# A change to a kernel

A Trainium2 kernel in raw Bass. Each change is traced through the code before it is run; then its result is given, and at the end why.

## The inputs

From the reference program:

~~~python
D_MODEL = 1024
BATCH = 1
SEQ = 256
DEPTH = 2
N_MIXERS = 3
CHUNK = 128
Q_BLOCK = 128
NORM_EPS = 1e-6
MEM_TOKENS = 256
MEM_HEADS = 4
MEM_HEAD_DIM = 128
MEM_WIDTH = MEM_HEADS * MEM_HEAD_DIM
GM_GROUPS = 8
GM_GROUP_DIM = 128
GM_WIDTH = GM_GROUPS * GM_GROUP_DIM
MLA_HEADS = 8
MLA_NOPE = 128
MLA_ROPE = 64
MLA_V = 128
MLA_Q_LORA = 768
MLA_KV_LORA = 256
ROPE_THETA = 10000.0
ML_HEADS = 4
ML_DV = 256
ML_DK = 128
CONV_K = 4
FF_DENSE = 2816
N_EXPERTS = 8
TOP_K = 2
FF_EXPERT = 1792
kernel_name = 'hybrid_gmlp_mla_mlstm_memory_moe_trunk'
~~~

The reference program's inputs, by name, type and shape:

~~~text
x: float32 [1, 256, 1024]
mem: float32 [1, 256, 1024]
positions: int32 [1, 256]
attn_norm: float32 [2, 1024]
mem_norm: float32 [2, 1024]
w_mem_kv: float32 [2, 1024, 1024]
ffn_norm: float32 [2, 1024]
final_norm: float32 [1024]
gm_w_in: float32 [1, 1024, 2560]
gm_v_norm: float32 [1, 1024]
gm_w_s: float32 [1, 8, 128, 128]
gm_b_s: float32 [1, 8, 128]
gm_w_out: float32 [1, 1536, 1024]
mla_w_in: float32 [1, 1024, 1600]
mla_q_norm: float32 [1, 768]
mla_w_uq: float32 [1, 768, 1536]
mla_kv_norm: float32 [1, 256]
mla_w_ukv: float32 [1, 256, 2048]
mla_w_out: float32 [1, 1536, 1024]
ml_w_in: float32 [0, 1024, 3592]
ml_conv_w: float32 [0, 4, 1024]
ml_conv_b: float32 [0, 1024]
ml_gate_b: float32 [0, 8]
ml_h_norm: float32 [0, 1024]
ml_w_out: float32 [0, 1536, 1024]
ff_w_gate: float32 [1, 1024, 2816]
ff_w_up: float32 [1, 1024, 2816]
ff_w_down: float32 [1, 2816, 1024]
moe_w_router: float32 [1, 1024, 8]
moe_b_router: float32 [1, 8]
moe_w_gate: float32 [1, 8, 1024, 1792]
moe_w_up: float32 [1, 8, 1024, 1792]
moe_w_down: float32 [1, 8, 1792, 1024]
~~~

## The kernel

This version passes the check below. Parts that the changes do not touch are left out, as marked.

~~~python
import numpy as np
import concourse.bass as bass
from concourse import mybir
from contextlib import ExitStack
F32 = mybir.dt.float32
F32R = mybir.dt.float32r
I32 = mybir.dt.int32
ALU = mybir.AluOpType
ACT = mybir.ActivationFunctionType
AX = mybir.AxisListType
P = 128
D = 1024
SEQ = 256
NT = SEQ // P
KD = D // P
MH = 4
MEMW = MH * P
GM = 1024
NG = GM // P
HEADS = 8
NOPE, ROPE = 128, 64
QK = NOPE + ROPE
QL, KVL = 768, 256
FF = 2816
FHALF = FF // 2
FB = FHALF // P
FCH = FHALF // 4
E = 8
FE = 1792
EB = FE // P
ECH = FE // 2
EN = ECH // 2
EPS = 1e-6
MEM_SCALE = float(P) ** -0.5
MLA_SCALE = float(QK) ** -0.5
NEG = -1e30
# ... lines 37 to 42 stand in the diff
def two_pi_parts():
    parts, rest = [], TWO_PI
# ... lines 45 to 50 left out
def build(nc, x, mem, positions, attn_norm, mem_norm, w_mem_kv, ffn_norm, final_norm,
# ... lines 52 to 58 left out
    def add(w, k0, k, c0, n):
        units.append((rows(w, k0, k, c0, n), k, n))
        return len(units) - 1
    def add_wide(w, c0):
        return [add(w, 0, 4, c0, 512), add(w, 4, 4, c0, 512)]
# ... lines 64 to 69 left out
    U_Q0 = [add(w, 0, KD, 2 * GM + c, 256) for c in (0, 256)]
    U_K0, U_V0 = add_kv(0)
    U_GV = [add_wide(w, GM + c) for c in (0, 512)]
    U_GU = [add_wide(w, c) for c in (0, 512)]
    U_O0 = add_out(gm_w_out[0])
    U_FF = []
    for h in range(2):
        gu = [(add(ff_w_gate[0], 0, KD, h * FHALF + c * FCH, FCH),
               add(ff_w_up[0], 0, KD, h * FHALF + c * FCH, FCH)) for c in range(4)]
# ... lines 79 to 87 stand in the diff
    U_OUT = (U_O0, U_O1)
    U_MOE = len(units)
# ... lines 90 to 93 left out
    def numbered(*jobs):
        first, n = {}, 0
        for name, count in jobs:
# ... lines 97 to 113 stand in the diff
    A_MOE = A_OF["experts"]
    T_OF = numbered(("x0", 4), ("mem0", 4), ("ws", 2), ("att0", 8), ("u", 4), ("fn0", 4),
                    ("fh0", 6), ("fh1", 6), ("mem1", 4), ("x1", 4), ("c", 4), ("att1", 7), ("rope", 3),
                    ("att1 last", 1), ("lat", 12), ("fn1", 4), ("experts", 0))
    T_X = [T_OF["x0"], T_OF["x1"]]
    T_MEM = [T_OF["mem0"], T_OF["mem1"]]
    T_WS, T_U = T_OF["ws"], T_OF["u"]
    T_FN = [T_OF["fn0"], T_OF["fn1"]]
    T_FH = [T_OF["fh0"], T_OF["fh1"]]
    T_C, T_ROPE = T_OF["c"], T_OF["rope"]
    T_MOE = T_OF["experts"]
    S_MEM = [0, 4]
    S_LAT = 8
    S_MOE = 14
    XN_OF = numbered(("x0", 4), ("mem0", 2), ("fn0", 4), ("mem1", 2), ("x1", 4), ("fn1", 4), ("final", NT))
    N_MEM, N_X, N_FN, N_CQ, N_CKV, N_FINAL = (0, 3), (1, 4), (2, 7), 5, 6, 8
    MEM_GROUPS = [(t, (2 * i, 2 * i + 1), SEQ) for t in range(NT) for i in range(2)]
# ... lines 131 to 139 left out
        def t_out(self, g):
            return self.t0 + 2 * g + 2 if g < self.n - 1 else self.last_out
    ctx = ExitStack()
    with ctx:
        def sb(name, shape, dt=F32):
            return ctx.enter_context(nc.sbuf_tensor(name, shape, dt))
        def sem(name):
            return ctx.enter_context(nc.semaphore(name))
# ... lines 148 to 161 left out
        kr = sb("kr", [P, 2, NT, P])
        kraw = sb("kraw", [P, NT, ROPE])
# ... lines 164 to 173 left out
        ssum = sb("ssum", [P, 9, 2])
        rstd = sb("rstd", [P, 9, 2])
# ... lines 176 to 183 left out
        wr = sb("wr", [P, KD, E])
# ... lines 185 to 192 left out
        A = [[ctx.enter_context(nc.psum_tensor(f"A{p}{t}", [P, 512], F32)) for t in range(2)]
             for p in range(2)]
        T = [ctx.enter_context(nc.psum_tensor(f"T{b}", [P, 512], F32)) for b in range(2)]
        S = [ctx.enter_context(nc.psum_tensor(f"S{b}", [P, 512], F32)) for b in range(2)]
        raw_full = [sem(f"raw_full{i}") for i in range(RAW)]
        hi_done = sem("hi_done")
        lo_done = sem("lo_done")
        used = sem("used")
        t_done, s_done = sem("t_done"), sem("s_done")
        mixed_done, route_mm, scat_done = sem("mixed_done"), sem("route_mm"), sem("scat_done")
# ... lines 203 to 209 stand in the diff
        consts = sem("consts")
        ssum_done = sem("ssum_done")
        rstd_done = sem("rstd_done")
        pool_step = sem("pool_step")
        xn_done = sem("xn_done")
        vss_done, vrs_done, vn_done = sem("vss_done"), sem("vrs_done"), sem("vn_done")
        max_done = sem("max_done")
        exp_done = sem("exp_done")
        prob_done = sem("prob_done")
        rope_ang, rope_cs, rope_done = sem("rope_ang"), sem("rope_cs"), sem("rope_done")
        kr_copied = sem("kr_copied")
        c_ready = sem("c_ready")
        rt_exp_in, rt_exp = sem("rt_exp_in"), sem("rt_exp")
        mask_done, route_done, moe_const = sem("mask_done"), sem("route_done"), sem("moe_const")
        sel_done = sem("sel_done")
# ... lines 225 to 230 left out
        xTv = [a[:, :].rearrange("p (k s) -> p k s", s=SEQ) for a in xT]
        wkv = [a[:, 0:FB * SEQ].rearrange("p (k s) -> p k s", s=SEQ) for a in wk]
# ... lines 233 to 236 left out
        xn = R1[:, :].rearrange("p (t d) -> p t d", t=NT)
        gu = xn
        lat = xn
        memt = R2[:, :].rearrange("p (t d) -> p t d", t=NT)
        gv = memt
        qn = R2[:, :].rearrange("p (h s) -> p h s", h=HEADS)
        xnT = R2[:, :].rearrange("p (k s) -> p k s", k=KD)
# ... lines 244 to 246 left out
        mq = R3[:, 2048:3072].rearrange("p (h s) -> p h s", h=MH)
# ... lines 248 to 260 left out
        junk, junk_v, junk_end = R3[:, 3072:4096], R3[:, 2048:3072], R1[:, 0:D]
        mem_heads = [Heads(MEM_GROUPS, S_MEM[i], T_OF[f"att{i}"], last, KD, mv)
                     for i, last in enumerate((T_OF["att0"] + 7, T_OF["att1 last"]))]
        lat_heads = Heads(LAT_GROUPS, S_LAT, T_OF["lat"], T_OF["lat"] + 11, 0, lv)
        def piece(ring, slots, u, i):
            k, n = shape_of(u)
            at, half = (u % slots) * UNIT, k * n // 2
# ... lines 268 to 272 left out
        def _(sp):
            def load(u, src):
                k, n = shape_of(u)
                at = (u % RAW) * UNIT
                if u >= RAW:
                    sp.wait_ge(lo_done, 2 * (u - RAW) + 2)
# ... lines 279 to 285 stand in the diff
            for u in range(1, U_MOE):
                load(u, units[u][0])
            def expert_loads(e, ve):
                for j in range(MU):
                    u = U_MOE + j
                    k, n = moe_shape[j]
                    if j < 8:
                        w = (moe_w_gate, moe_w_up)[j // 2 % 2]
                        k0, c0 = 4 * (j % 2), ECH * (j // 4)
                    else:
                        w, k0, c0 = moe_w_down, 7 * ((j - 8) // 2), 512 * (j % 2)
                    src = w[0, bass.ds(e, 1), k0 * P:(k0 + k) * P, c0:c0 + n]
                    at = (u % RAW) * UNIT
                    sp.wait_ge(lo_done, ve * (2 * MU) + 2 * (u - RAW) + 2)
# ... lines 300 to 314 left out
        def _(pe):
            def a_job(j):
                if j >= 2:
                    pe.wait_ge(a_free[j % 2], 2 * (j // 2))
                return A[j % 2]
# ... lines 320 to 338 left out
            def project(u, pair, acts, k0=0, first=True, final=True, before=None):
                k, n = shape_of(u)
                for kk in range(k):
                    if before and kk in before:
                        before[kk]()
                    split_ready(u, kk)
                    for t in range(NT):
                        last = three(pair[t][:, 0:n], [a[:, k0 + kk, t * P:(t + 1) * P] for a in acts],
                                     (part(hi, u, kk, 0, n), part(lo, u, kk, 0, n)),
                                     first and kk == 0, final and kk == k - 1)
                last.then_inc(used, 1)
            def project_T(u, out, acts, c0, first=True, late=()):
                k = shape_of(u)[0]
                for kk in range(k):
                    if kk == 4:
                        transposed(*late)
                    if first:
                        split_ready(u, kk)
# ... lines 357 to 365 stand in the diff
            def transposes(j, blocks):
# ... lines 367 to 370 left out
            def transposed(*jobs):
                for j in jobs:
                    pe.wait_ge(t_free[j % 2], 2 * (j // 2 + 1))
            def half_T(src, name, j0, half, parts=2):
                for t in range(NT):
                    pe.wait_ge(xn_done, XN_OF[name] + (2 * half + t + 1 if parts == 2 else t + 1))
                    transposes(j0 + 2 * half + t, [src[:, t, (4 * half + i) * P:(4 * half + i + 1) * P]
                                                   for i in range(4)])
            def attend(a, g, scores):
                if g + 1 < a.n:
                    t, hs, n = a.groups[g + 1]
                    bank = s_job(a.s0 + g + 1)
                    for i, hd in enumerate(hs):
                        last = scores(bank[:, i * n:(i + 1) * n], hd, t, n)
                    last.then_inc(s_done, 1)
                if 0 <= g < a.n:
                    pe.wait_ge(prob_done, a.s0 + g + 1)
                    transposes(a.t_prob(g), [PP[:, g % 2, i * P:(i + 1) * P] for i in range(4)])
                if g >= 1:
                    t, hs, n = a.groups[g - 1]
                    transposed(a.t_prob(g - 1))
                    bank = t_job(a.t_out(g - 1))
                    nk = n // P
                    for i, hd in enumerate(hs):
                        for b in range(nk):
                            at = (i * nk + b) * P
                            last = nc.tensor.matmul(bank[:, i * P:(i + 1) * P],
                                                    a.values[:, b, hd * P:(hd + 1) * P],
                                                    PPT[:, (g - 1) % 2, at:at + P],
                                                    start=b == 0, stop=b == nk - 1)
                    last.then_inc(t_done, 1)
# ... lines 402 to 404 left out
            def lat_scores(out, hd, t, n):
                nc.tensor.matmul(out, qn[:, hd, t * P:(t + 1) * P], kn[:, hd, 0:n],
                                 start=True, stop=False)
                return nc.tensor.matmul(out, qrT[:, hd // 2, t * P:(t + 1) * P],
# ... lines 409 to 415 stand in the diff
                    stages[i]()
# ... lines 417 to 423 stand in the diff
            half_T(xn, "x0", T_X[0], 0)
            half_T(xn, "x0", T_X[0], 1)
# ... lines 426 to 430 left out
            pe.wait_ge(ws_in, 16)
# ... lines 432 to 436 left out
            pair = a_job(A_V[0])
            for n, u in enumerate(U_V0):
                project(u, pair, wkv, 4 * n, n == 0, n == 1)
            att = mem_heads[0]
            for i in range(2):
                pair = a_job(A_GV + i)
# ... lines 443 to 451 left out
            pair = a_job(A_GU)
            project(U_GU[0][0], pair, xTv, 0, True, False)
# ... lines 454 to 479 stand in the diff
            transposed(T_FN[0], T_FN[0] + 1)
            for hf in range(2):
                gu_units, down_units = U_FF[hf]
                j0, tj = A_FF[hf], T_FH[hf]
                def hidden_T(i, b0, nb, chunks, t0=0):
                    j = j0 + 2 * chunks - 1
                    pe.wait_ge(a_free[j % 2], 2 * (j // 2 + 1))
                    for t in range(NT):
                        transposes(tj + 2 * i + t, [fhid[:, t, (b0 + b) * P:(b0 + b + 1) * P]
                                                    for b in range(nb)])
                for c in range(4):
                    project(gu_units[c][0], a_job(j0 + 2 * c), xTv,
                            before={4: second_half_T} if hf == 0 and c == 0 else None)
# ... lines 493 to 496 left out
                    project(gu_units[c][1], a_job(j0 + 2 * c + 1), xTv)
                for c in range(4):
# ... lines 499 to 510 stand in the diff
            pair = a_job(A_V[1])
            project(U_V1[0], pair, xTv, 0, True, False)
            half_T(xn, "x1", T_X[1], 0)
# ... lines 514 to 534 stand in the diff
            for i in range(4):
                u, pair = U_UQ[i], a_job(A_UQ + i)
# ... lines 537 to 547 left out
                last.then_inc(used, 1)
# ... lines 549 to 553 left out
            def keys_values(i):
# ... lines 555 to 565 left out
                last.then_inc(used, 1)
# ... lines 567 to 574 left out
            for j in (A_UKV, A_UKV + 1):
                emptied(j)
# ... lines 577 to 606 stand in the diff
            mask = rt[:, 0]
            nc.tensor.matmul(pair[0][:, 0:E], tris[:, :], mask[:, 0, :], start=True, stop=True)
# ... lines 609 to 613 left out
            def gather(tj, it):
                for b in range(2):
                    pe.wait_ge(t_free[(tj + b) % 2], it * 8 + 2 * ((tj + b) // 2))
                    bank = T[(tj + b) % 2]
                    for i in range(4):
                        d = 4 * b + i
                        n = 0
                        for src in (xs[1], xs[0]):
                            for t in range(NT):
                                last = nc.tensor.matmul(bank[:, i * P:(i + 1) * P],
                                                        src[:, t, d * P:(d + 1) * P],
                                                        sel[:, t * P:(t + 1) * P], start=n == 0, stop=n == 3)
                                n += 1
                    last.then_inc(t_done, 1)
# ... lines 628 to 683 left out
            with pe.Fori(0, rounds) as ve:
                U = U_MOE
# ... lines 686 to 705 left out
                for j in (t1 + 4, t1 + 5):
# ... lines 707 to 713 stand in the diff
        @block.scalar
        def _(act):
            def act_copy(out, in_):
                return nc.scalar.activation(out, in_, ACT.Copy)
            def split(u, it=0):
                act.wait_ge(raw_full[u % RAW], it * (16 * MU // RAW) + 16 * (u // RAW + 1))
                if u >= SPLIT:
                    act.wait_ge(used, it * MU + u - SPLIT + 1)
                for i in range(2):
                    act_copy(piece(hi, SPLIT, u, i), piece(raw, RAW, u, i)).then_inc(hi_done, 1)
            def square_sums(n, src, n_cols=D, c0=0, scratch=junk):
                for t in range(NT):
                    if n or t:
                        act.wait_ge(ssum_done, 2 * n + t)
                    nc.scalar.activation(scratch[:, 0:n_cols], src[:, t, c0:c0 + n_cols], ACT.Square,
                                         accum_out=ssum[:, n, t:t + 1]).then_inc(ssum_done, 1)
# ... lines 730 to 734 left out
            def half_hi(j0, acts, half):
                for t in range(NT):
                    t_hi(j0 + 2 * half + t, acts[0][:, 4 * half:4 * half + 4, t * P:(t + 1) * P])
            def two_heads(u, j, out):
                act.wait_ge(used, u + 1)
                act_copy(out, A[j % 2][0][:, :].rearrange("p (h s) -> p h s", h=2)
                         ).then_inc(a_free[j % 2], 2)
# ... lines 742 to 768 left out
            def scaled(n, t):
                return rstd[:, n, t:t + 1]
            act.dma_start(wsr, gm_w_s[0].rearrange("g t s -> t g s")).then_inc(ws_in, 16)
# ... lines 772 to 776 left out
            act.dma_start(wr[:, :, :], moe_w_router[0].rearrange("(k p) e -> p k e", p=P)).then_inc(rout_in, 16)
# ... lines 778 to 780 left out
            half_hi(T_X[0], xTv, 1)
# ... lines 782 to 792 stand in the diff
                split(U_K0[i] + 2)
            def memory_values(layer, us):
                split(us[0] + 2)
                j = A_V[layer]
                act.wait_ge(used, us[1] + 1)
                act_copy(mv[:, 0, :], A[j % 2][0][:, :]).then_inc(a_free[j % 2], 1)
            memory_values(0, U_V0)
            split(U_V0[1] + 2)
            att = mem_heads[0]
            act.wait_ge(rstd_done, N_X[0] + 1)
            def gelu(u, j, dst, i):
                act.wait_ge(used, u + 1)
                for t in range(NT):
                    nc.scalar.activation(dst[:, t, i * 512:(i + 1) * 512], A[j % 2][t][:, :], ACT.Gelu,
                                         scale=scaled(N_X[0], t)).then_inc(a_free[j % 2], 1)
# ... lines 808 to 814 left out
            split(U_GU[0][0] + 2)
            attend(att, 4, mem_scale(0))
# ... lines 817 to 823 stand in the diff
                    t_hi(T_U + 2 * b + t, xTv[0][:, 4 * b:4 * b + 4, t * P:(t + 1) * P])
            def residual_in(j0):
# ... lines 826 to 836 stand in the diff
            square_sums(N_FN[0], h)
            half_hi(T_FN[0], xTv, 1)
            split(c1 + 2)
            act.wait_ge(rstd_done, N_FN[0] + 1)
            for hf in range(2):
                gu_units, down_units = U_FF[hf]
                j0, tj = A_FF[hf], T_FH[hf]
# ... lines 844 to 846 left out
                for c in range(4):
                    g, u = gu_units[c]
                    act.wait_ge(used, g + 1)
# ... lines 850 to 853 left out
                    for t in range(NT):
                        nc.scalar.activation(fsilu[:, t, :], A[j % 2][t][:, 0:FCH], ACT.Silu,
                                             scale=scaled(N_FN[0], t)).then_inc(a_free[j % 2], 1)
                    if c >= 2:
                        hidden_hi(c - 2, 4 * (c - 2), 4)
                    split(g + 2)
# ... lines 860 to 865 stand in the diff
                        nc.scalar.activation(cs[:, :, :, :], cs[:, :, :, :], ACT.Sin).then_inc(rope_cs, 1)
# ... lines 867 to 874 stand in the diff
            square_sums(N_X[1], h)
# ... lines 876 to 880 left out
            act.wait_ge(used, U_V1[1] + 1)
            j = A_V[1]
            act_copy(mv[:, 0, :], A[j % 2][0][:, :]).then_inc(a_free[j % 2], 1)
# ... lines 884 to 906 stand in the diff
                act.wait_ge(used, u + 1)
                act_copy(qn[:, 2 * i:2 * i + 2, :], A[j % 2][0][:, :].rearrange("p (h s) -> p h s", h=2)
# ... lines 909 to 911 left out
            def keys_values(i):
                u, j = U_UKV[i], A_UKV + 2 * i
                act.wait_ge(used, u + 1)
# ... lines 915 to 917 left out
                act_copy(lv[:, 0, i * 512:(i + 1) * 512], A[j % 2][0][:, :]).then_inc(a_free[j % 2], 1)
# ... lines 919 to 929 left out
            att = lat_heads
            attend(att, -1, lat_scale)
            keys_values(1)
# ... lines 933 to 940 stand in the diff
            def router_in(half):
# ... lines 942 to 956 left out
            def gathered_hi(tj, it):
                for b in range(2):
                    j = tj + b
                    act.wait_ge(t_done, it * 8 + j + 1)
                    act_copy(xg[0][:, b * 512:(b + 1) * 512], T[j % 2][:, :]).then_inc(t_free[j % 2], 1)
# ... lines 962 to 983 left out
            with act.Fori(0, rounds) as ve:
# ... lines 985 to 1000 left out
                split(U + 9, ve)
# ... lines 1002 to 1016 stand in the diff
            def step(ins):
# ... lines 1018 to 1020 left out
            def split(u, it=0):
                for i in range(2):
                    dve.wait_ge(hi_done, it * (2 * MU) + 2 * u + i + 1)
                    nc.vector.tensor_tensor(piece(lo, SPLIT, u, i), piece(raw, RAW, u, i),
                                            piece(hi, SPLIT, u, i).bitcast(F32), ALU.subtract
                                            ).then_inc(lo_done, 1)
            def normalise(n, src, dst, gain):
                dve.wait_ge(rstd_done, n + 1)
                for t in range(NT):
                    nc.vector.scalar_tensor_tensor(dst[:, t, :], src[:, t, :], rstd[:, n, t:t + 1],
                                                   gain[:, :], ALU.mult, ALU.mult).then_inc(xn_done, 1)
# ... lines 1032 to 1044 left out
            def half_lo(j0, acts, half):
                for t in range(NT):
                    hi_part, lo_part = [a[:, 4 * half:4 * half + 4, t * P:(t + 1) * P] for a in acts]
                    t_lo(j0 + 2 * half + t, lo_part, hi_part)
# ... lines 1049 to 1075 left out
            def mem_stage(layer, g, u):
                maxima(mem_heads[layer], g, lambda t: qscale[:, layer, t:t + 1], False)
                if u:
                    split(u)
                probabilities(mem_heads[layer], g)
# ... lines 1081 to 1083 left out
            def memory_values(layer, us):
                j = A_V[layer]
                dve.wait_ge(used, us[1] + 1)
                nc.vector.tensor_copy(mv[:, 1, :], A[j % 2][1][:, :]).then_inc(a_free[j % 2], 1)
            def add_residual(j, c0, n, u):
                dve.wait_ge(used, u + 1)
                for t in range(NT):
                    nc.vector.tensor_tensor(h[:, t, c0:c0 + n], A[j % 2][t][:, 0:n], h[:, t, c0:c0 + n],
                                            ALU.add).then_inc(a_free[j % 2], 1)
# ... lines 1093 to 1100 stand in the diff
            half_lo(T_X[0], xTv, 1)
            split(1)
            dve.wait_ge(gb1_first, 16)
# ... lines 1104 to 1111 stand in the diff
            for i in range(2):
                j = T_WS + i
# ... lines 1114 to 1130 left out
            for t in range(NT):
# ... lines 1132 to 1134 left out
                if t == 0:
                    step(red)
# ... lines 1137 to 1142 stand in the diff
                v = gv[:, t, :].rearrange("p (g c) -> p g c", g=NG)
# ... lines 1144 to 1157 stand in the diff
                    u_g = gu[:, :, g * P:(g + 1) * P]
                    mixed = A[j % 2][i // 2][:, (i % 2) * SEQ:(i % 2 + 1) * SEQ]
# ... lines 1160 to 1174 stand in the diff
            add_residual(A_OUT[0], 0, 512, c0)
            added(A_OUT[0])
# ... lines 1177 to 1208 left out
            for hf in range(2):
# ... lines 1210 to 1215 left out
                for c in range(4):
# ... lines 1217 to 1220 left out
                    dve.wait_ge(used, u + 1)
                    jg, ju = j0 + 2 * c, j0 + 2 * c + 1
                    dve.wait_ge(a_free[jg % 2], 2 * (jg // 2 + 1))
                    for t in range(NT):
                        nc.vector.scalar_tensor_tensor(fhid[:, t, c * FCH:(c + 1) * FCH],
                                                       A[ju % 2][t][:, 0:FCH], rstd[:, N_FN[0], t:t + 1],
                                                       fsilu[:, t, :], ALU.mult, ALU.mult
                                                       ).then_inc(a_free[ju % 2], 1)
# ... lines 1229 to 1234 stand in the diff
                        dve.wait_ge(mem2_in, 16)
                        normalise(N_MEM[1], memt, memt, GB1)
# ... lines 1237 to 1244 stand in the diff
            times_gain(0, GB2)
            times_gain(1, GB2)
# ... lines 1247 to 1249 left out
            half_lo(T_X[1], wkv, 0)
            memory_values(1, U_V1)
# ... lines 1252 to 1264 stand in the diff
                for n, c0, c1 in ((N_CQ, 0, QL), (N_CKV, QL, D)):
                    last = nc.vector.scalar_tensor_tensor(lat[:, t, c0:c1], lat[:, t, c0:c1],
                                                          rstd[:, n, t:t + 1], GB1[:, c0:c1],
# ... lines 1268 to 1283 stand in the diff
                for i, (a, b) in enumerate(((x1, c), (x2, s_), (x2, c), (x1, s_))):
                    step(nc.vector.tensor_tensor(scratch[i], a, b, ALU.mult))
# ... lines 1286 to 1312 left out
            def keys_values(i):
                u, j = U_UKV[i], A_UKV + 2 * i
                dve.wait_ge(used, u + 1)
# ... lines 1316 to 1326 left out
            keys_values(1)
# ... lines 1328 to 1334 stand in the diff
            dve.wait_ge(gb1_in, 80)
# ... lines 1336 to 1354 left out
            for t in range(NT):
                last = nc.vector.scalar_tensor_tensor(lg[:, t, :], A[j % 2][t][:, 0:E],
# ... lines 1357 to 1400 left out
            def gathered_lo(tj, it):
                for b in range(2):
                    j, cols = tj + b, slice(b * 512, (b + 1) * 512)
                    dve.wait_ge(t_free[j % 2], it * 8 + 2 * (j // 2) + 1)
                    nc.vector.tensor_tensor(xg[1][:, cols], T[j % 2][:, :], xg[0][:, cols].bitcast(F32),
                                            ALU.subtract).then_inc(t_free[j % 2], 1)
# ... lines 1407 to 1440 left out
            with dve.Fori(0, rounds) as ve:
# ... lines 1442 to 1450 left out
                dve.wait_ge(t_done, ve * 8 + t1 + 2)
# ... lines 1452 to 1457 left out
                split(U + 9, ve)
# ... lines 1459 to 1466 stand in the diff
            output_lo(1, rounds)
# ... lines 1468 to 1549 left out
~~~

## The check

Each version is built for the chip and then run in the instruction-level simulator with its race detector on. The run must end, and the outputs must be finite and agree with the reference within bounds. A version can fail by a data race, a semaphore race, a deadlock, NaN or inf, wrong values, a read of memory that it has not written, or a refusal by the build. The simulator fills memory that was never written with NaN and refuses most reads of bytes that still belong to an earlier tile. The race detector takes semaphore waits and drains, with what follows from them, as order. Queue order serves between TensorE's matmuls and transposes, except in the row-tile case below; on another engine it does not order a compute instruction's write after an earlier compute instruction's read, whatever the distance. It also counts as data races, when nothing orders them, two engines on one PSUM bank and 32-partition quadrant, reads included; two matmuls from different row tiles of one tiling mode into one bank and quadrant; and two Pool instructions in which different Q7 cores both read or both write the same 16 partitions, the cores being counted from each operand's start partition. A wait on an engine's compute instruction covers its earlier compute instructions. Most reads of SBUF or PSUM bytes last written under another tensor's name are refused, padding included.

## Change 1, to the kernel above

~~~diff
--- before.py
+++ after.py
@@ -37,6 +37,7 @@
 MAGIC = 12582912.0
 TWO_PI = 2 * np.pi
 CAT = KD + MH
+C_CHUNKS = ((0, 384), (384, 352), (736, 352))
 OUT_ROWS = (KD, 0, 4)
 UNIT = 3584
 RAW, SPLIT = 3, 2
@@ -79,9 +80,8 @@
         U_FF.append((gu, [add(ff_w_down[0], h * FB, FB, c * 256, 256) for c in range(4)]))
     U_K1, U_V1 = add_kv(1)
     w = mla_w_in[0]
-    U_C = [add_wide(w, c) for c in (0, 512)]
+    U_C = [add(w, 0, KD, c0, n) for c0, n in C_CHUNKS]
     U_Q1 = [add(w, 0, KD, QL + KVL + ROPE + c, 256) for c in (0, 256)]
-    U_KR = add(w, 0, KD, QL + KVL, ROPE)
     U_UQ = [add(mla_w_uq[0], 0, QL // P, c * 2 * QK, 2 * QK) for c in range(4)]
     U_UKV = [add(mla_w_ukv[0], 0, KVL // P, c * 1024, 1024) for c in range(2)]
     U_O1 = add_out(mla_w_out[0])
@@ -97,17 +97,17 @@
             first[name] = n
             n += count
         return first
-    A_OF = numbered(("q0", 2), ("k0", 2), ("v0", 1), ("gv", 2), ("gu", 2), ("mix", 2), ("out0", 2),
-                    ("ff0", 12), ("ff1", 12), ("k1", 2), ("v1", 1), ("c", 2), ("q1", 2), ("kr", 1),
+    A_OF = numbered(("q0", 2), ("k0", 2), ("v0", 1), ("gv", 2), ("gu", 4), ("out0", 2),
+                    ("ff0", 12), ("ff1", 12), ("k1", 2), ("v1", 1), ("c", 3), ("q1", 2),
                     ("uq", 4), ("ukv", 4), ("out1", 2), ("router", 2), ("experts", 0))
     A_Q = [A_OF["q0"], A_OF["q1"]]
     A_K = [A_OF["k0"], A_OF["k1"]]
     A_V = [A_OF["v0"], A_OF["v1"]]
     A_GV, A_GU = A_OF["gv"], A_OF["gu"]
-    A_MIX = A_OF["mix"]
+    A_MIX = A_GU + 1
     A_OUT = [A_OF["out0"], A_OF["out1"]]
     A_FF = [A_OF["ff0"], A_OF["ff1"]]
-    A_C, A_KR = A_OF["c"], A_OF["kr"]
+    A_C = A_OF["c"]
     A_UQ = A_OF["uq"]
     A_UKV = A_OF["ukv"]
     A_RT = A_OF["router"]
@@ -203,7 +203,8 @@
         a_free = [sem(f"a_free{i}") for i in range(2)]
         t_free = [sem(f"t_free{i}") for i in range(2)]
         s_free = [sem(f"s_free{i}") for i in range(2)]
-        x_in, mem_in, ws_in = sem("x_in"), sem("mem_in"), sem("ws_in")
+        x_in = [sem(f"x_in{i}") for i in range(2)]
+        mem_in, ws_in = sem("mem_in"), sem("ws_in")
         gb1_first, gb2_first = sem("gb1_first"), sem("gb2_first")
         gb1_in, gb2_in = sem("gb1_in"), sem("gb2_in")
         gbs_in, rope_in, rout_in, mem2_in = sem("gbs_in"), sem("rope_in"), sem("rout_in"), sem("mem2_in")
@@ -279,7 +280,10 @@
                 sp.dma_start(raw[:, at:at + k * n].rearrange("p (k n) -> p k n", n=n),
                              src).then_inc(raw_full[u % RAW], 16)
             sp.dma_start(GB2[:, :], attn_norm[0].partition_broadcast(P)).then_inc(gb2_first, 16)
-            sp.dma_start(h[:, :, :], x[0].rearrange("(t p) d -> p t d", p=P)).then_inc(x_in, 16)
+            for half in range(2):
+                cols = slice(half * 512, (half + 1) * 512)
+                sp.dma_start(h[:, :, cols], x[0][:, cols].rearrange("(t p) d -> p t d", p=P)
+                             ).then_inc(x_in[half], 16)
             load(0, units[0][0])
             sp.dma_start(memt, mem[0].rearrange("(t p) d -> p t d", p=P)).then_inc(mem_in, 16)
             sp.dma_start(GB1[:, :], mem_norm[0].partition_broadcast(P)).then_inc(gb1_first, 16)
@@ -357,9 +361,11 @@
                     last = three(out, (part(hi, u, kk, c0, P), part(lo, u, kk, c0, P)),
                                  [a[:, kk, :] for a in acts], kk == 0, kk == k - 1)
                 return last
-            def heads_T(u, j, acts, late=()):
+            def heads_T(u, j, acts, late=(), between=None):
                 bank = a_job(j)[0]
                 for i in range(2):
+                    if i and between:
+                        between()
                     last = project_T(u, bank[:, i * SEQ:(i + 1) * SEQ], acts, i * P, i == 0,
                                      () if i else late)
                 last.then_inc(used, 1)
@@ -409,7 +415,7 @@
                                         krT[:, hd % 2, 0:n], start=False, stop=True)
             def emptied(j):
                 pe.wait_ge(a_free[j % 2], 2 * (j // 2 + 1))
-            def out_projection(layer, stages, before_last):
+            def out_projection(layer, stages, inside):
                 pair = [None, None]
                 for i in range(6):
                     r, c = i // 2, i % 2
@@ -417,7 +423,7 @@
                     if r == 0:
                         pair[c] = a_job(A_OUT[layer] + c)
                     project(U_OUT[layer][r][c], pair[c], xTv, OUT_ROWS[r], r == 0, r == 2,
-                            before_last if i == 5 else None)
+                            inside.get(i))
             def nothing():
                 pass
             pe.wait_ge(consts, 1)
@@ -454,26 +460,29 @@
             attend(att, 3, mem_scores)
             project(U_GU[0][1], pair, xTv, 4, False, True)
             attend(att, 4, mem_scores)
-            pair = a_job(A_GU + 1)
-            for n, u in enumerate(U_GU[1]):
-                project(u, pair, xTv, 4 * n, n == 0, n == 1)
-            pe.wait_ge(vn_done, NT)
-            for j in range(2):
-                pair = a_job(A_MIX + j)
+            def mix(j):
+                pair = a_job(A_MIX + 2 * j)
                 for i in range(4):
                     g = 4 * j + i
                     last = nc.tensor.matmul(pair[i // 2][:, (i % 2) * SEQ:(i % 2 + 1) * SEQ], wsT[:, g, :],
                                             gv[:, :, g * P:(g + 1) * P], start=True, stop=True)
                 last.then_inc(mixed_done, 1)
+            pair = a_job(A_GU + 2)
+            project(U_GU[1][0], pair, xTv, 0, True, False)
+            pe.wait_ge(vn_done, NT)
+            mix(0)
+            project(U_GU[1][1], pair, xTv, 4, False, True)
+            mix(1)
             def gated_T(b):
-                emptied(A_MIX + b)
+                emptied(A_MIX + 2 * b)
                 for t in range(NT):
                     transposes(T_U + 2 * b + t, [gu[:, t, (4 * b + i) * P:(4 * b + i + 1) * P]
                                                  for i in range(4)])
-            out_projection(0, (lambda: transposed(att.t_out(2), att.t_out(3)), lambda: gated_T(0),
-                               lambda: transposed(T_U, T_U + 1), lambda: gated_T(1),
+            gated_T(0)
+            out_projection(0, (lambda: transposed(att.t_out(2), att.t_out(3)), lambda: gated_T(1),
+                               lambda: transposed(T_U, T_U + 1), nothing,
                                lambda: transposed(T_U + 2, T_U + 3), nothing),
-                           {3: lambda: half_T(xn, "fn0", T_FN[0], 0)})
+                           {5: {3: lambda: half_T(xn, "fn0", T_FN[0], 0)}})
             def second_half_T():
                 half_T(xn, "fn0", T_FN[0], 1)
                 transposed(T_FN[0] + 2, T_FN[0] + 3)
@@ -499,12 +508,14 @@
                     u, pair = down_units[c], a_job(j0 + 8 + c)
                     if c == 0:
                         transposed(tj, tj + 1, tj + 2, tj + 3)
-                    def last_hidden_T():
-                        hidden_T(2, 8, 3, 4)
-                        transposed(tj + 4, tj + 5)
-                    project(u, pair, wkv, before={8: last_hidden_T} if c == 0 else None)
-                    if hf == 1 and c >= 2:
-                        half_T(memt, "mem1", T_MEM[1], c - 2, 1)
+                    before = {}
+                    if c == 0:
+                        before = {5: lambda: hidden_T(2, 8, 3, 4), 8: lambda: transposed(tj + 4, tj + 5)}
+                    if hf == 1 and c == 3:
+                        before = {4: lambda: half_T(memt, "mem1", T_MEM[1], 1, 1)}
+                    project(u, pair, wkv, before=before)
+                    if hf == 1 and c == 2:
+                        half_T(memt, "mem1", T_MEM[1], 0, 1)
             transposed(T_MEM[1], T_MEM[1] + 1)
             for i in range(2):
                 heads_T(U_K1[i], A_K[1] + i, xTv, (T_MEM[1] + 2, T_MEM[1] + 3))
@@ -514,21 +525,16 @@
             project(U_V1[1], pair, xTv, 4, False, True)
             half_T(xn, "x1", T_X[1], 1)
             transposed(T_X[1], T_X[1] + 1)
-            for i in range(2):
-                pair = a_job(A_C + i)
-                for n, u in enumerate(U_C[i]):
-                    if n == 1 and i == 0:
-                        transposed(T_X[1] + 2, T_X[1] + 3)
-                    project(u, pair, wkv, 4 * n, n == 0, n == 1)
-            for i in range(2):
-                heads_T(U_Q1[i], A_Q[1] + i, wkv)
-            pe.wait_ge(c_ready, NT)
+            for i in range(3):
+                project(U_C[i], a_job(A_C + i), wkv,
+                        before=None if i else {4: lambda: transposed(T_X[1] + 2, T_X[1] + 3)})
             def latents_T(half):
+                pe.wait_ge(c_ready, NT)
                 for t in range(NT):
                     transposes(T_C + 2 * half + t, [lat[:, t, (4 * half + i) * P:(4 * half + i + 1) * P]
                                                     for i in range(4)])
-            latents_T(0)
-            project(U_KR, a_job(A_KR), wkv)
+            heads_T(U_Q1[0], A_Q[1], wkv)
+            heads_T(U_Q1[1], A_Q[1] + 1, wkv, between=lambda: latents_T(0))
             latents_T(1)
             transposed(T_C, T_C + 1)
             att = mem_heads[1]
@@ -577,30 +583,34 @@
             att = lat_heads
             attend(att, -1, lat_scores)
             keys_values(1)
-            for j in (A_UKV + 2, A_UKV + 3):
-                emptied(j)
+            def stage_2():
+                for j in (A_UKV + 2, A_UKV + 3):
+                    emptied(j)
+                attend(att, 2, lat_scores)
+            def rows_8():
+                attend(att, 0, lat_scores)
+                transposed(mem_heads[1].t_out(2), mem_heads[1].t_out(3))
             def rows_0():
-                attend(att, 2, lat_scores)
                 attend(att, 3, lat_scores)
                 transposed(att.t_out(0), att.t_out(1), att.t_out(2))
             def rows_4():
-                attend(att, 5, lat_scores)
                 attend(att, 6, lat_scores)
                 transposed(att.t_out(3), att.t_out(4), att.t_out(5))
-            def rows_8():
-                attend(att, 0, lat_scores)
-                transposed(mem_heads[1].t_out(2), mem_heads[1].t_out(3))
-            out_projection(1, (rows_8, lambda: attend(att, 1, lat_scores), rows_0,
-                               lambda: attend(att, 4, lat_scores), rows_4, nothing),
-                           {3: lambda: half_T(xn, "fn1", T_FN[1], 0)})
-            half_T(xn, "fn1", T_FN[1], 1)
-            transposed(*range(T_FN[1], T_FN[1] + 4))
+            out_projection(1, (rows_8, nothing, rows_0, nothing, rows_4, nothing),
+                           {0: {3: lambda: attend(att, 1, lat_scores)}, 1: {2: stage_2},
+                            2: {3: lambda: attend(att, 4, lat_scores)},
+                            3: {2: lambda: attend(att, 5, lat_scores)},
+                            5: {3: lambda: half_T(xn, "fn1", T_FN[1], 0)}})
             pair = a_job(A_RT)
             pe.wait_ge(rout_in, 32)
-            for t in range(NT):
-                for kk in range(KD):
-                    last = nc.tensor.matmul(pair[t][:, 0:E], xnT[:, kk, t * P:(t + 1) * P], wr[:, kk, :],
-                                            start=kk == 0, stop=kk == KD - 1)
+            for half in range(2):
+                if half:
+                    half_T(xn, "fn1", T_FN[1], 1)
+                transposed(T_FN[1] + 2 * half, T_FN[1] + 2 * half + 1)
+                for t in range(NT):
+                    for kk in range(4 * half, 4 * half + 4):
+                        last = nc.tensor.matmul(pair[t][:, 0:E], xnT[:, kk, t * P:(t + 1) * P],
+                                                wr[:, kk, :], start=kk == 0, stop=kk == KD - 1)
             last.then_inc(route_mm, 1)
             pair = a_job(A_RT + 1)
             pe.wait_ge(mask_done, 1)
@@ -707,7 +717,8 @@
                     pe.wait_ge(t_free[j % 2], ve * 8 + 2 * (j // 2 + 1))
                 down(ve, U + 10, 0, 1)
                 pe.wait_ge(sel_done, ve + 2)
-                gather(t1 + 6, ve)
+                with pe.If(ve < rounds - 1):
+                    gather(t1 + 6, ve)
                 down(ve, U + 11, 1, 1)
             scatter(0, rounds)
             scatter(1, rounds)
@@ -782,11 +793,14 @@
             act.wait_ge(mem_in, 16)
             square_sums(N_MEM[0], memt)
             split(1)
+            for half in range(2):
+                act.wait_ge(x_in[half], 16)
             square_sums(N_X[0], h)
-            for i in range(2):
-                two_heads(U_Q0[i], A_Q[0] + i, mq[:, 2 * i:2 * i + 2, :])
-                split(U_Q0[i] + 2)
+            two_heads(U_Q0[0], A_Q[0], mq[:, 0:2, :])
+            split(U_Q0[0] + 2)
+            two_heads(U_Q0[1], A_Q[0] + 1, mq[:, 2:4, :])
             half_hi(T_MEM[0], wkv, 0)
+            split(U_Q0[1] + 2)
             half_hi(T_MEM[0], wkv, 1)
             for i in range(2):
                 two_heads(U_K0[i], A_K[0] + i, mk[:, 2 * i:2 * i + 2, :])
@@ -817,7 +831,7 @@
             gelu(U_GU[0][1], A_GU, gu, 0)
             split(U_GU[0][1] + 2)
             split(U_GU[1][0] + 2)
-            gelu(U_GU[1][1], A_GU + 1, gu, 1)
+            gelu(U_GU[1][1], A_GU + 2, gu, 1)
             split(U_GU[1][1] + 2)
             def gated_hi(b):
                 for t in range(NT):
@@ -826,11 +840,10 @@
                 for j in (j0, j0 + 1):
                     act.wait_ge(a_free[j % 2], 2 * (j // 2 + 1))
             (a0, a1), (b0, b1), (c0, c1) = U_OUT[0]
+            gated_hi(0)
             split(a0 + 2)
-            gated_hi(0)
-            split(a1 + 2)
             gated_hi(1)
-            for u in (b0, b1, c0):
+            for u in (a1, b0, b1, c0):
                 split(u + 2)
             half_hi(T_FN[0], xTv, 0)
             residual_in(A_OUT[0])
@@ -860,6 +873,8 @@
                     split(u + 2)
                 hidden_hi(2, 8, 3)
                 for c in range(4):
+                    if hf == 1 and c == 3:
+                        half_hi(T_MEM[1], xTv, 1)
                     split(down_units[c] + 2)
                     if hf == 0 and c == 3:
                         act.wait_ge(rope_ang, 1)
@@ -867,8 +882,8 @@
                     if hf == 1 and c == 0:
                         act.wait_ge(mem2_in, 16)
                         square_sums(N_MEM[1], memt)
-                    if hf == 1 and c >= 2:
-                        half_hi(T_MEM[1], xTv, c - 2)
+                    if hf == 1 and c == 2:
+                        half_hi(T_MEM[1], xTv, 0)
             residual_in(A_FF[1] + 10)
             for j in (A_FF[1] + 8, A_FF[1] + 9):
                 act.wait_ge(a_free[j % 2], 2 * (j // 2 + 1))
@@ -884,23 +899,23 @@
             half_hi(T_X[1], wkv, 1)
             split(U_V1[1] + 2)
             act.wait_ge(rstd_done, N_X[1] + 1)
-            for i in range(2):
-                split(U_C[i][0] + 2)
-                act.wait_ge(used, U_C[i][1] + 1)
+            for i, (c0, n) in enumerate(C_CHUNKS):
                 j = A_C + i
-                nc.scalar.activation(lat[:, 0, i * 512:(i + 1) * 512], A[j % 2][0][:, :], ACT.Copy,
+                act.wait_ge(used, U_C[i] + 1)
+                n = min(n, D - c0)
+                nc.scalar.activation(lat[:, 0, c0:c0 + n], A[j % 2][0][:, 0:n], ACT.Copy,
                                      scale=scaled(N_X[1], 0)).then_inc(a_free[j % 2], 1)
-                split(U_C[i][1] + 2)
-            for j in (A_C, A_C + 1):
+                split(U_C[i] + 2)
+            for j in range(A_C, A_C + 3):
                 act.wait_ge(a_free[j % 2], 2 * (j // 2 + 1))
             square_sums(N_CQ, lat, QL)
             square_sums(N_CKV, lat, KVL, QL)
-            for i in range(2):
-                two_heads(U_Q1[i], A_Q[1] + i, mq[:, 2 * i:2 * i + 2, :])
-                split(U_Q1[i] + 2)
+            two_heads(U_Q1[0], A_Q[1], mq[:, 0:2, :])
+            split(U_Q1[0] + 2)
             half_hi(T_C, xTv, 0)
-            split(U_KR + 2)
+            two_heads(U_Q1[1], A_Q[1] + 1, mq[:, 2:4, :])
             half_hi(T_C, xTv, 1)
+            split(U_Q1[1] + 2)
             att = mem_heads[1]
             for i in range(4):
                 u, j = U_UQ[i], A_UQ + i
@@ -933,8 +948,7 @@
             split(U_UKV[1] + 2)
             attend(att, 0, lat_scale)
             (a0, a1), (b0, b1), (c0, c1) = U_OUT[1]
-            for u, stages in ((a0, (1,)), (a1, (2, 3)), (b0, (4,)), (b1, (5, 6)), (c0, ())):
-                act.wait_ge(used, u + 1)
+            for stages, u in (((1,), a0), ((2, 3), a1), ((4,), b0), ((5, 6), b1), ((), c0)):
                 for g in stages:
                     attend(att, g, lat_scale)
                 split(u + 2)
@@ -1002,15 +1016,20 @@
                 hidden_hi(1, t1 + 4, ve)
                 split(U + 10, ve)
                 split(U + 11, ve)
-                gathered_hi(t1 + 6, ve)
                 with act.If(ve < rounds - 1):
+                    gathered_hi(t1 + 6, ve)
                     split(U, ve + 1)
                     split(U + 1, ve + 1)
             output_hi(0, rounds)
             output_hi(1, rounds)
-            for c in range(2):
-                act.wait_ge(s_free[(S_MOE + 4 + c) % 2], rounds * 3 + (S_MOE + 4 + c) // 2 + 1)
-            square_sums(N_FINAL, h, scratch=junk_end)
+            for t in range(NT):
+                for c in range(2):
+                    s = S_MOE + 2 + 2 * t + c
+                    act.wait_ge(s_free[s % 2], rounds * 3 + s // 2 + 1)
+                if t:
+                    act.wait_ge(ssum_done, 2 * N_FINAL + 1)
+                nc.scalar.activation(junk_end, h[:, t, :], ACT.Square,
+                                     accum_out=ssum[:, N_FINAL, t:t + 1]).then_inc(ssum_done, 1)
         @block.vector
         def _(dve):
             steps = [0]
@@ -1093,8 +1112,9 @@
             def added(j):
                 dve.wait_ge(a_free[j % 2], 2 * (j // 2 + 1))
             dve.wait_ge(gb2_first, 16)
-            dve.wait_ge(x_in, 16)
+            dve.wait_ge(x_in[0], 16)
             times_gain(0, GB2)
+            dve.wait_ge(x_in[1], 16)
             times_gain(1, GB2)
             half_lo(T_X[0], xTv, 0)
             split(0)
@@ -1104,8 +1124,8 @@
             dve.wait_ge(mem_in, 16)
             normalise(N_MEM[0], memt, memt, GB1)
             split(U_Q0[0] + 2)
+            half_lo(T_MEM[0], wkv, 0)
             split(U_Q0[1] + 2)
-            half_lo(T_MEM[0], wkv, 0)
             half_lo(T_MEM[0], wkv, 1)
             dve.wait_ge(consts, 1)
             dve.wait_ge(ssum_done, 2 * N_X[0] + 2)
@@ -1137,6 +1157,7 @@
                 else:
                     red.then_inc(vss_done, 1)
             mem_stage(0, 3, U_GU[0][0] + 2)
+            mem_stage(0, 4, U_GU[0][1] + 2)
             dve.wait_ge(vrs_done, 1)
             dve.wait_ge(gb1_in, 16)
             for t in range(NT):
@@ -1144,14 +1165,11 @@
                 step(nc.vector.tensor_tensor(v, v, vrs[:, t, :].unsqueeze(2).to_broadcast([P, NG, P]),
                                              ALU.mult))
                 nc.vector.tensor_tensor(gv[:, t, :], gv[:, t, :], GB1[:, :], ALU.mult).then_inc(vn_done, 1)
-            mem_stage(0, 4, U_GU[0][1] + 2)
             split(U_GU[1][0] + 2)
-            split(U_GU[1][1] + 2)
             dve.wait_ge(gbs_in, 16)
-            for j in (A_GU, A_GU + 1):
-                dve.wait_ge(a_free[j % 2], 2 * (j // 2 + 1))
-            for jj in range(2):
-                j = A_MIX + jj
+            def gate(jj):
+                added(A_GU + 2 * jj)
+                j = A_MIX + 2 * jj
                 dve.wait_ge(mixed_done, jj + 1)
                 for i in range(4):
                     g = 4 * jj + i
@@ -1160,15 +1178,18 @@
                     last = nc.vector.scalar_tensor_tensor(u_g, mixed.rearrange("p (t c) -> p t c", t=NT),
                                                           gbs[:, g:g + 1], u_g, ALU.add, ALU.mult)
                 last.then_inc(a_free[j % 2], 2)
+            gate(0)
+            split(U_GU[1][1] + 2)
             def gated_lo(b):
                 for t in range(NT):
                     hi_part, lo_part = [a[:, 4 * b:4 * b + 4, t * P:(t + 1) * P] for a in xTv]
                     t_lo(T_U + 2 * b + t, lo_part, hi_part)
             (a0, a1), (b0, b1), (c0, c1) = U_OUT[0]
+            gated_lo(0)
+            gate(1)
             split(a0 + 2)
-            gated_lo(0)
+            gated_lo(1)
             split(a1 + 2)
-            gated_lo(1)
             split(b0 + 2)
             split(b1 + 2)
             dve.wait_ge(gb2_in, 16)
@@ -1229,6 +1250,8 @@
                     split(u + 2)
                 hidden_lo(2, 8, 3)
                 for c in range(4):
+                    if hf == 1 and c == 3:
+                        half_lo(T_MEM[1], xTv, 1)
                     add_residual(j0 + 8 + c, c * 256, 256, down_units[c])
                     if hf == 1 and c == 1:
                         dve.wait_ge(gb1_in, 32)
@@ -1237,8 +1260,8 @@
                     split(down_units[c] + 2)
                     if hf == 0 and c == 1:
                         rotary_angles()
-                    if hf == 1 and c >= 2:
-                        half_lo(T_MEM[1], xTv, c - 2)
+                    if hf == 1 and c == 2:
+                        half_lo(T_MEM[1], xTv, 0)
             dve.wait_ge(gb2_in, 32)
             for c in range(4):
                 added(A_FF[1] + 8 + c)
@@ -1252,13 +1275,17 @@
             half_lo(T_X[1], wkv, 1)
             split(U_V1[1] + 2)
             memory_scale(1)
-            for i in range(2):
-                split(U_C[i][0] + 2)
-                dve.wait_ge(used, U_C[i][1] + 1)
+            for i, (c0, n) in enumerate(C_CHUNKS):
                 j = A_C + i
-                nc.vector.tensor_scalar(lat[:, 1, i * 512:(i + 1) * 512], A[j % 2][1][:, :],
-                                        rstd[:, N_X[1], 1:2], None, ALU.mult).then_inc(a_free[j % 2], 1)
-                split(U_C[i][1] + 2)
+                dve.wait_ge(used, U_C[i] + 1)
+                if c0 + n > D:
+                    for t in range(NT):
+                        last = nc.vector.tensor_scalar(kraw[:, t, :], A[j % 2][t][:, D - c0:n],
+                                                       rstd[:, N_X[1], t:t + 1], None, ALU.mult)
+                    n = D - c0
+                nc.vector.tensor_scalar(lat[:, 1, c0:c0 + n], A[j % 2][1][:, 0:n], rstd[:, N_X[1], 1:2], None,
+                                        ALU.mult).then_inc(a_free[j % 2], 1)
+                split(U_C[i] + 2)
             dve.wait_ge(rstd_done, N_CKV + 1)
             dve.wait_ge(gb1_in, 64)
             for t in range(NT):
@@ -1268,16 +1295,10 @@
                                                           ALU.mult, ALU.mult)
                 last.then_inc(c_ready, 1)
             split(U_Q1[0] + 2)
+            half_lo(T_C, xTv, 0)
+            half_lo(T_C, xTv, 1)
             split(U_Q1[1] + 2)
-            half_lo(T_C, xTv, 0)
-            dve.wait_ge(used, U_KR + 1)
-            for t in range(NT):
-                nc.vector.tensor_scalar(kraw[:, t, :], A[A_KR % 2][t][:, 0:ROPE],
-                                        rstd[:, N_X[1], t:t + 1], None, ALU.mult
-                                        ).then_inc(a_free[A_KR % 2], 1)
-            split(U_KR + 2)
-            half_lo(T_C, xTv, 1)
-            added(A_KR)
+            added(A_C + 2)
             def rotate(src, dst, scratch, heads):
                 c, s_ = [cs[:, i].unsqueeze(2).to_broadcast([P, NT, heads, 32]) for i in range(2)]
                 x1, x2 = src[:, :, :, 0:32], src[:, :, :, 32:64]
@@ -1328,7 +1349,7 @@
             split(U_UKV[1] + 2)
             lat_stage(0)
             (a0, a1), (b0, b1), (c0, c1) = U_OUT[1]
-            for u, stages in ((a0, (1,)), (a1, (2, 3)), (b0, (4,)), (b1, (5, 6))):
+            for stages, u in (((1,), a0), ((2, 3), a1), ((4,), b0), ((5, 6), b1)):
                 for g in stages:
                     lat_stage(g)
                 split(u + 2)
@@ -1459,8 +1480,8 @@
                 hidden_lo(1, t1 + 4, ve)
                 split(U + 10, ve)
                 split(U + 11, ve)
-                gathered_lo(t1 + 6, ve)
                 with dve.If(ve < rounds - 1):
+                    gathered_lo(t1 + 6, ve)
                     split(U, ve + 1)
                     split(U + 1, ve + 1)
             output_lo(0, rounds)
~~~

### Trace

1. Hunks in order.
- `C_CHUNKS`: three 8-row units of 384, 352, 352 columns replace `U_C` and `U_KR`.
- `A_OF`: "gu" takes 4 jobs with the mixes interleaved, "c" 3, "kr" gone.
- `x_in` becomes two semaphores over two DMAs into `h`.
- PE: `heads_T(between)`, `out_projection(inside)`, `mix`, `gated_T(0)` earlier, FF `before` hooks, latents, latent attention hooks, router by halves, `gather` under `If`.
- ACT: `x_in` waits, reordered splits, gelu on `A_GU + 2`, chunk copies, a `used` wait dropped in the out1 loop, final square sums per t.
- DVE: `gate`, reordered splits, `kraw` from chunk 2, `gathered_lo` under `If`.

2. Numbering. A jobs: q0 0, k0 2, v0 4, gv 5, gu 7 to 10, out0 11, ff0 13, ff1 25, k1 37, v1 39, c 40 to 42, q1 43, uq 45. The old list also reached 45 (2+2+1 against 3+2). Units fall from 4+2+1 to 3+2, so `U_MOE` drops by 2; ring slots are `u % RAW` and the waits use `u // RAW`, both computed from u. 8×384 = 3072 and 8×352 = 2816 fit `UNIT` 3584; 384 columns fit a bank; 736+352 = 1088 = QL+KVL+ROPE.

3. Who orders reads of `h` after the DMAs? DVE waits `x_in[0]`, then `x_in[1]`, each to 16 on its own semaphore; ACT waits both. The body of `times_gain` is left out; the `half_T` waits `2*half + t + 1` indicate column halves. Lines 778 to 781 are left out.

4. Gating jobs: 7 gelu 0 (A[1]), 8 mix 0 (A[0]), 9 gelu 1 (A[1]), 10 mix 1 (A[0]). PE takes `a_job(9)`: `a_free[1] >= 8`, jobs 1, 3, 5, 7 emptied. `mix(0)` needs `a_free[0] >= 8`, jobs 0 to 6. `mix(1)` needs 10, given by `gate(0)`. `gate(0)` has `added(7)` = 8 and `gate(1)` has `added(9)` = 10 on `a_free[1]`, so each gelu write of `gu` precedes the gate. `gated_T(b)` waits `emptied(8)` = 10 and `emptied(10)` = 12. `mix(0)` writes A[0] while the open group of job 9 sits in A[1], so the written-bits are untouched.

5. Deadlock in that stretch? Let g = `U_GU[0][0]`. PE: project g+2, `vn_done`, mix 0, project g+3, mix 1, `gated_T(0)`. DVE: split g+2, stage 4 with split g+3, vn, split g+4, gate 0, split g+5, `gated_lo(0)`, gate 1. Split g+4 needs ACT, which needs `used` of g+2; PE issues that before its `vn_done` wait. ACT split g+5 follows gelu 1, which needs only g+3. At out0, `a_job(12)` needs `a_free[0] >= 12` from gate 1, before DVE `split(a0 + 2)`; `gated_T(1)` precedes project a1, and `split(a1 + 2)` follows `gated_hi(1)` and `gated_lo(1)`. The chain closes. T jobs u+0, u+1 now write `xTv` earlier, but PE issues them after project g+3, the last reader of the old `xTv`.

6. FF down. At kk 5 of c = 0, `hidden_T(2, …)` transposes the blocks for `wkv` rows 8 to 10, read from kk 8 after `transposed(tj + 4, tj + 5)`. ACT `hidden_hi(2, 8, 3)` precedes `split(down_units[0] + 2)`. For mem1 half 1, inside the c = 3 project, ACT and DVE take `half_hi`/`half_lo` before split(d3+2) and `add_residual(c=3)`, which need `used` of d3; PE's T slots wait on half 0, emptied in trip c = 2. No cycle remains.

7. Chunk evacuation, job 42, pair A[0]. Trips 0 and 1: ACT reads `A[j % 2][0]`, DVE reads `A[j % 2][1]`, different banks. Trip 2: c0 = 736, n = 352, `c0 + n > D`. DVE runs `tensor_scalar(kraw[:, t, :], A[0][t][:, 288:352], …)` for t = 0 and 1, so it reads bank `A00`. ACT runs `activation(lat[:, 0, 736:1024], A[0][0][:, 0:288], …)` on the same bank, all 128 partitions. Is there an order between them?

8. ACT before its copy: `act.wait_ge(used, U_C[2] + 1)`, earlier `split(U_C[1] + 2)`, whose waits are `raw_full` and `used`. DVE before its read: `dve.wait_ge(used, U_C[2] + 1)`, earlier `split(U_C[1] + 2)`, which waits `hi_done` for a unit that ACT splits before its trip-2 copy, so that wait does not cover the copy. The ACT copy signals `a_free[0]`, and DVE first waits on it at `added(A_C + 2)`, far later; its `hi_done` wait in `split(U_C[2] + 2)` also comes after the read. In the other direction, `used` for unit `U_C[2]` comes from PE, which cannot depend on a DVE read that itself waits on that increment; the `last` of the `kraw` loop increments nothing. Both engines are released by one increment and read `A00`. The Trainium skill, "PSUM — Partial Sum Buffer", states that ScalarE and VectorE reads of one bank and quadrant collide even on disjoint columns, and the check counts this as a data race. The old code had DVE alone reading both banks of the kr job. The pair is unordered on every schedule.

9. Remaining points on that job. `a_free[0]` still gets 2 for job 42; DVE's increment on the later `lat` op covers its `kraw` reads, so `a_job(44)` (`>= 44`) and `added(42)` are sound. ACT waits 42, 42, 44 before `square_sums`.

10. Latents. With q = `U_Q1[0]` = `U_C[2] + 1`: both q and q+1 are split inside the chunk loop. PE `latents_T(0)` needs `c_ready`, which DVE gives before `split(q + 2)`; that split needs only `used` of q. `latents_T(1)` needs T_C, T_C+1 emptied by ACT `half_hi(T_C, xTv, 0)` and DVE `half_lo`, both ahead of anything waiting on q+1. No hang here.

11. Latent attention. PE order: stage 0, stage 1 inside a0, stage 2 inside a1, 3, 4 inside b0, 5 inside b1, 6. ACT takes stages (2, 3) then `split(a1 + 2)`; stage 3 on PE precedes project b0, whose unit was split after stage 1. Stages (5, 6) precede `split(b1 + 2)`, used only by c1. The dropped `used` wait is repeated inside `split`. The ACT and DVE `attend` bodies are left out.

12. Router by halves: `pair[0]` and `pair[1]` are separate banks, each with one `start` at kk 0 and accumulation to kk 7; the transposes between go to T banks. The readers of `xnT` follow `transposed` for their half.

13. Expert loop. Skipping the last gather removes two `t_done` and four `t_free` increments on all three engines alike. Whether `scatter` or `output_*` wait on T counts after the loop is left out. The final square sums wait s = 16, 17 for t = 0 and 18, 19 for t = 1; the mapping of those slots to t is left out.

14. Weighing. The counts and orders traced in steps 3 to 6 and 9 to 12 close, and the step 13 points come late and rest on unprinted lines. The conflict in step 8 is certain on every schedule and lies in layer 1, before them. The forecast is a data race on PSUM bank `A00`, between ACT's copy into `lat` and DVE's read into `kraw[:, 0, :]`.

Verdict before the run: it fails with a data race (chance of passing: 4 in 100).

### Result

The version failed with a data race.

~~~text
PsumBankConflict: PSUM bank conflict (core 0): Activation READ(A00) and the earlier DVE READ(A00) both use PSUM bank 0, partitions 0-31, and nothing orders them: the earlier instruction is DVE instruction #258 and engine Activation is only synchronized with DVE instructions through #254.
Prior Instruction I-5815 : DVE TensorScalarPtr wait:S[used]>=51 out=[dt.float32@kraw_set:[[128, 128], [1, 64]]] in=[dt.float32@A00_set+288:[[512, 128], [1, 64]], dt.float32@rstd_set+8:[[18, 128], [1, 1]]] op0=AluOpType.mult reverse0=False op1=AluOpType.bypass reverse1=False apply_transpose=False is_tensor_scalar_addr=False is_scalar_tensor_tensor=False is_tensor_tensor_scan=False negate_second_output=False 
Current Instruction I-4890 : ACT Activation wait:S[used]>=51 out=[dt.float32@R1_set+736:[[2048, 128], [1, 288]]] in=[dt.float32@A00_set:[[512, 128], [1, 288]], 0, dt.float32@rstd_set+8:[[18, 128], [1, 1]], 0] func=ActivationFunctionType.Copy  update:S[a_free0]++1
~~~

## Trying a fix

Step 8 found this fault: `used` >= 51 is `U_C[2] + 1`, DVE #258 reads `A00` from column 288 into `kraw`, and Activation, synchronized only through #254, reads columns 0 to 287. DVE must wait for the ACT copy's `a_free[0]` increment, count 43, before the loop.

~~~diff
--- before.py
+++ after.py
@@ -1280,4 +1280,5 @@
                 dve.wait_ge(used, U_C[i] + 1)
                 if c0 + n > D:
+                    dve.wait_ge(a_free[j % 2], 2 * (j // 2) + 1)
                     for t in range(NT):
                         last = nc.vector.tensor_scalar(kraw[:, t, :], A[j % 2][t][:, D - c0:n],
~~~

Jobs 0 to 40 leave `a_free[0]` at 42, and DVE adds its own increment only after the loop, so 43 can come only from the ACT copy. That copy waits for nothing DVE does later, so no cycle arises, and 44 remains the full count. The remaining risk is a second fault hidden behind the first: the latent attention, the router halves or the skipped last gather, which rest partly on left-out lines. A pass is more likely than not. Chance of passing: 70 in 100.

The patched version passed the check.

The pass confirms that the one added wait removes the conflict. It cures the fault, though the patched version was not run on a chip. It orders slightly more than needed: it stands before the loop, so DVE's reads of `A01`, for `kraw[:, 1, :]` and for `lat`, also wait for the ACT copy. The hunks of the change were tested only together.

## Why change 1 failed

The rule that decides it comes from the check and from the Trainium skill, "PSUM — Partial Sum Buffer": ScalarE and VectorE reads of one bank and quadrant that nothing orders can collide, even on disjoint columns.

Before the change `A_KR` was a job that DVE alone emptied, and in the chunk jobs each engine kept to its own bank.

By the same page a chip would be harmed when the reads overlap: `PSUM_COLLISION`, status 1004, mostly wrong read data (not run).

The trace in hindsight. Steps 7 and 8 decided it and hold. One detail of step 3 is false: the lines left out are 778 to 780, and line 781, `half_hi(T_X[0], xTv, 1)`, is printed. It did not bear on the forecast.

Steps 3, 11 and 13 rested on left-out lines (`times_gain`, the bodies of ACT's `attend` and of `lat_stage`, which is what the DVE code calls there, `scatter` and `output_*`, the slot mapping of the final square sums). The patched version keeps those changes, so in the simulator they raise no fault; on the chip they are not run.

To carry over. When a change merges two PSUM jobs into one, or gives an engine an extra read from an accumulator, list per bank and quadrant which engines access it and check that any two engines' accesses there, reads included, are ordered by a wait, directly or through other waits; disjoint columns and a shared wait on the matmul do not order them.
